# Earlier loading of the compression weights on the sync queue, with the block-building step moved later and the small parameter loads re-sequenced

A Trainium2 kernel in raw Bass, reviewed for correctness before it was run.

## The reference

~~~python
import math
import jax
import jax.numpy as jnp
from jax import lax
import numpy as np
D_MODEL = 1024
BATCH = 1
SEQ = 256
DEPTH = 1
MEM_LEN = 256
NSA_HEAD_DIM = 64
NSA_WIDTH = D_MODEL // 2
NSA_HEADS = NSA_WIDTH // NSA_HEAD_DIM
NSA_KV_GROUPS = 2
NSA_Q_PER_KV = NSA_HEADS // NSA_KV_GROUPS
CMP_BLOCK = 32
CMP_STRIDE = 16
CMP_HIDDEN = 2 * NSA_HEAD_DIM
SLC_BLOCK = 64
SLC_TOPN = 16
SLC_QBLOCK = 64
WIN = 512
WIN_QBLOCK = 128
FORCE_SCORE = 1e4
HG_DK = 128
HG_DV = HG_DK
HG_HEADS = (D_MODEL - NSA_WIDTH) // HG_DK
HG_CHUNK = 64
XA_HEADS = 4
XA_HEAD_DIM = D_MODEL // XA_HEADS
PEER_HEADS = 8
PEER_NKEYS = 128
PEER_N_EXPERTS = PEER_NKEYS * PEER_NKEYS
PEER_DKEY = 128
PEER_TOPK = 16
PEER_TOKEN_BLOCK = 128
IN_SPLITS = (NSA_WIDTH,) + (NSA_KV_GROUPS * NSA_HEAD_DIM,) * 6 + (NSA_HEADS * 3,) + (HG_HEADS * HG_DK, HG_HEADS * HG_DK, HG_HEADS * HG_DV, HG_HEADS * HG_DV)
IN_COLS = sum(IN_SPLITS)
LN_EPS = 1e-5
NEG_INF = -1e30
DEEPNORM_ALPHA = (2.0 * DEPTH) ** 0.25
DEEPNORM_BETA = (8.0 * DEPTH) ** -0.25
kernel_name = 'nsa_hgrn2_peer_deepnorm_hybrid'
def _layer_norm(x, g, b):
    xf = x.astype(jnp.float32)
    mu = jnp.mean(xf, axis=-1, keepdims=True)
    var = jnp.mean(jnp.square(xf - mu), axis=-1, keepdims=True)
    y = (xf - mu) * lax.rsqrt(var + LN_EPS)
    return (y * g.astype(jnp.float32) + b.astype(jnp.float32)).astype(x.dtype)
def _masked_softmax(s, mask):
    return jax.nn.softmax(jnp.where(mask, s, NEG_INF), axis=-1)
def _compress(blocks, pos_emb, w1, w2):
    b, nc, l, g, dh = blocks.shape
    h = (blocks + pos_emb[None, None, :, None, :]).transpose(0, 1, 3, 2, 4).reshape(b, nc, g, l * dh)
    return jax.nn.gelu(h @ w1) @ w2
def _nsa(q, k_cmp, v_cmp, k_slc, v_slc, k_win, v_win, gate_logits, cmp_pos, cmp_w1, cmp_w2):
    B, S = q.shape[0], q.shape[1]
    G, R, Dh = NSA_KV_GROUPS, NSA_Q_PER_KV, NSA_HEAD_DIM
    scale = Dh ** -0.5
    qg = q.reshape(B, S, G, R, Dh)
    pos = np.arange(S)
    n_cmp = (S - CMP_BLOCK) // CMP_STRIDE + 1
    cmp_idx = np.arange(n_cmp)[:, None] * CMP_STRIDE + np.arange(CMP_BLOCK)[None, :]
    kc = _compress(k_cmp[:, cmp_idx], cmp_pos[0], cmp_w1[0], cmp_w2[0])
    vc = _compress(v_cmp[:, cmp_idx], cmp_pos[1], cmp_w1[1], cmp_w2[1])
    cmp_valid = cmp_idx[:, -1][None, :] <= pos[:, None]
    s_cmp = jnp.einsum('bsgrd,bngd->bgrsn', qg, kc).astype(jnp.float32) * scale
    p_cmp = _masked_softmax(s_cmp, cmp_valid) * cmp_valid.any(-1)[:, None]
    o_cmp = jnp.einsum('bgrsn,bngd->bsgrd', p_cmp.astype(vc.dtype), vc)
    n_slc = S // SLC_BLOCK
    n_top = min(SLC_TOPN, n_slc)
    slc_start = np.arange(n_slc) * SLC_BLOCK
    cmp_start = np.arange(n_cmp) * CMP_STRIDE
    overlap = ((cmp_start[:, None] < slc_start[None, :] + SLC_BLOCK)
               & (cmp_start[:, None] + CMP_BLOCK > slc_start[None, :])).astype(np.float32)
    imp = jnp.einsum('bgrsn,nj->bsgj', p_cmp, jnp.asarray(overlap))
    cur = pos // SLC_BLOCK
    jb = np.arange(n_slc)
    forced = (jb[None] == 0) | (jb[None] == cur[:, None]) | (jb[None] == cur[:, None] - 1)
    future = jb[None] > cur[:, None]
    sel_score = jnp.where(future[None, :, None, :], -jnp.inf,
                          jnp.where(forced[None, :, None, :], FORCE_SCORE, imp))
    _, sel_idx = lax.top_k(sel_score, n_top)
    ks_b = k_slc.reshape(B, n_slc, SLC_BLOCK, G, Dh).transpose(0, 3, 1, 2, 4)
    vs_b = v_slc.reshape(B, n_slc, SLC_BLOCK, G, Dh).transpose(0, 3, 1, 2, 4)
    nqb = S // SLC_QBLOCK
    q_blocks = qg.reshape(B, nqb, SLC_QBLOCK, G, R, Dh).swapaxes(0, 1)
    i_blocks = sel_idx.reshape(B, nqb, SLC_QBLOCK, G, n_top).swapaxes(0, 1)
    p_blocks = jnp.asarray(pos.reshape(nqb, SLC_QBLOCK))
    b_ix = jnp.arange(B)[:, None, None, None]
    g_ix = jnp.arange(G)[None, None, :, None]
    def slc_block(args):
        qb, ib, pb = args
        kg = ks_b[b_ix, g_ix, ib]
        vg = vs_b[b_ix, g_ix, ib]
        s = jnp.einsum('bqgrd,bqgnld->bqgrnl', qb, kg).astype(jnp.float32) * scale
        key_pos = ib[..., None] * SLC_BLOCK + jnp.arange(SLC_BLOCK)
        ok = (key_pos <= pb[None, :, None, None, None])[:, :, :, None]
        s = jnp.where(ok, s, NEG_INF)
        p = jax.nn.softmax(s.reshape(B, SLC_QBLOCK, G, R, n_top * SLC_BLOCK), axis=-1).reshape(s.shape)
        return jnp.einsum('bqgrnl,bqgnld->bqgrd', p.astype(vg.dtype), vg)
    o_slc = lax.map(slc_block, (q_blocks, i_blocks, p_blocks)).swapaxes(0, 1).reshape(B, S, G, R, Dh)
    nwb = S // WIN_QBLOCK
    band = np.arange(nwb)[:, None] * WIN_QBLOCK + np.arange(WIN + WIN_QBLOCK)[None, :]
    key_pos_w = band - WIN
    q_pos_w = pos.reshape(nwb, WIN_QBLOCK)
    win_ok = ((key_pos_w[:, None, :] <= q_pos_w[:, :, None])
              & (key_pos_w[:, None, :] > q_pos_w[:, :, None] - WIN)
              & (key_pos_w[:, None, :] >= 0))
    pad = ((0, 0), (WIN, 0), (0, 0), (0, 0))
    kband = jnp.pad(k_win, pad)[:, band].swapaxes(0, 1)
    vband = jnp.pad(v_win, pad)[:, band].swapaxes(0, 1)
    qw = qg.reshape(B, nwb, WIN_QBLOCK, G, R, Dh).swapaxes(0, 1)
    def win_block(args):
        qb, kb, vb, mb = args
        s = jnp.einsum('bqgrd,bkgd->bgrqk', qb, kb).astype(jnp.float32) * scale
        p = _masked_softmax(s, mb[None, None, None])
        return jnp.einsum('bgrqk,bkgd->bqgrd', p.astype(vb.dtype), vb)
    o_win = lax.map(win_block, (qw, kband, vband, jnp.asarray(win_ok))).swapaxes(0, 1).reshape(B, S, G, R, Dh)
    gates = jax.nn.sigmoid(gate_logits.astype(jnp.float32)).reshape(B, S, G, R, 3).astype(q.dtype)
    o = gates[..., 0:1] * o_cmp + gates[..., 1:2] * o_slc + gates[..., 2:3] * o_win
    return o.reshape(B, S, NSA_WIDTH)
def _hgrn2(q, f_logits, i, g, lower_bound, norm_w):
    B, S = q.shape[0], q.shape[1]
    H, Dk, Dv, C = HG_HEADS, HG_DK, HG_DV, HG_CHUNK
    nc = S // C
    lb = lower_bound[None, None]
    f = lb + (1.0 - lb) * jax.nn.sigmoid(f_logits.astype(jnp.float32).reshape(B, S, H, Dk))
    k = 1.0 - f
    log_f = jnp.log(f)
    def chunks(a, d):
        return a.astype(jnp.float32).reshape(B, nc, C, H, d).transpose(1, 0, 3, 2, 4)
    causal = np.tril(np.ones((C, C), dtype=bool))[None, None, :, :, None]
    def step(state, inp):
        qc, kc, vc, gc = inp
        b = jnp.cumsum(gc, axis=2)
        decay = jnp.exp(jnp.where(causal, b[:, :, :, None, :] - b[:, :, None, :, :], -jnp.inf))
        attn = jnp.einsum('bhtd,bhsd,bhtsd->bhts', qc, kc, decay)
        o = jnp.einsum('bhts,bhse->bhte', attn, vc) + jnp.einsum('bhtd,bhde->bhte', qc * jnp.exp(b), state)
        b_last = b[:, :, -1:, :]
        new_state = (jnp.exp(b_last[:, :, 0, :])[..., None] * state
                     + jnp.einsum('bhsd,bhse->bhde', kc * jnp.exp(b_last - b), vc))
        return new_state, o
    state0 = jnp.zeros((B, H, Dk, Dv), jnp.float32)
    _, o = lax.scan(step, state0, (chunks(q, Dk), chunks(k, Dk), chunks(i, Dv), chunks(log_f, Dk)))
    o = o.transpose(1, 0, 3, 2, 4).reshape(B, S, H, Dv)
    o = o * lax.rsqrt(jnp.mean(jnp.square(o), axis=-1, keepdims=True) + LN_EPS) * norm_w.astype(jnp.float32)
    o = o * jax.nn.silu(g.astype(jnp.float32).reshape(B, S, H, Dv))
    return o.reshape(B, S, H * Dv).astype(q.dtype)
def _hybrid_mixer(x, w_in, cmp_pos, cmp_w1, cmp_w2, lower_bound, norm_w, w_out):
    B, S, _ = x.shape
    h = x @ w_in
    offs = [int(o) for o in np.cumsum(IN_SPLITS)[:-1]]
    q_a, kc, vc, ks, vs, kw, vw, gate_a, q_b, f_b, i_b, g_b = jnp.split(h, offs, axis=-1)
    def kv(a):
        return a.reshape(B, S, NSA_KV_GROUPS, NSA_HEAD_DIM)
    o_a = _nsa(q_a.reshape(B, S, NSA_HEADS, NSA_HEAD_DIM), kv(kc), kv(vc), kv(ks), kv(vs), kv(kw), kv(vw),
               gate_a, cmp_pos, cmp_w1, cmp_w2)
    o_b = _hgrn2(q_b, f_b, i_b, g_b, lower_bound, norm_w)
    return jnp.concatenate([o_a, o_b], axis=-1) @ w_out
def _memory_cross_attention(x, mem, wq, wkv, wo):
    B, S, _ = x.shape
    M = mem.shape[1]
    q = (x @ wq).reshape(B, S, XA_HEADS, XA_HEAD_DIM)
    kvm = (mem @ wkv).reshape(B, M, 2, XA_HEADS, XA_HEAD_DIM)
    k, v = kvm[:, :, 0], kvm[:, :, 1]
    s = jnp.einsum('bshd,bmhd->bhsm', q, k).astype(jnp.float32) * XA_HEAD_DIM ** -0.5
    p = jax.nn.softmax(s, axis=-1)
    o = jnp.einsum('bhsm,bmhd->bshd', p.astype(v.dtype), v).reshape(B, S, XA_HEADS * XA_HEAD_DIM)
    return o @ wo
def _peer(x, wq, sub_keys, down, up):
    B, S, D = x.shape
    T = B * S
    t = x.reshape(T, D)
    qry = (t @ wq).reshape(T, PEER_HEADS, 2, PEER_DKEY // 2)
    s = jnp.einsum('thcd,hcnd->thcn', qry, sub_keys).astype(jnp.float32)
    s1, i1 = lax.top_k(s[:, :, 0], PEER_TOPK)
    s2, i2 = lax.top_k(s[:, :, 1], PEER_TOPK)
    cand_s = (s1[..., :, None] + s2[..., None, :]).reshape(T, PEER_HEADS, PEER_TOPK * PEER_TOPK)
    cand_i = (i1[..., :, None] * PEER_NKEYS + i2[..., None, :]).reshape(T, PEER_HEADS, PEER_TOPK * PEER_TOPK)
    top_s, top_pos = lax.top_k(cand_s, PEER_TOPK)
    expert = jnp.take_along_axis(cand_i, top_pos, axis=-1)
    gate = jax.nn.softmax(top_s, axis=-1)
    nb = T // PEER_TOKEN_BLOCK
    E = PEER_HEADS * PEER_TOPK
    def block(args):
        tb, eb, gb = args
        a = jax.nn.gelu(jnp.einsum('ted,td->te', down[eb], tb).astype(jnp.float32), approximate=False)
        return jnp.einsum('te,ted->td', (a * gb).astype(up.dtype), up[eb])
    out = lax.map(block, (t.reshape(nb, PEER_TOKEN_BLOCK, D), expert.reshape(nb, PEER_TOKEN_BLOCK, E),
                          gate.reshape(nb, PEER_TOKEN_BLOCK, E)))
    return out.reshape(B, S, D)
def setup_inputs(seed: int = 0) -> dict:
    key = jax.random.key(seed)
    ks = jax.random.split(key, 18)
    def nrm(k, shape, scale):
        return jax.random.normal(k, shape, jnp.float32) * scale
    D = D_MODEL
    return {
        'x': nrm(ks[0], (BATCH, SEQ, D), 1.0),
        'mem': nrm(ks[1], (BATCH, MEM_LEN, D), 1.0),
        'w_in': nrm(ks[2], (DEPTH, D, IN_COLS), D ** -0.5),
        'cmp_pos': nrm(ks[3], (DEPTH, 2, CMP_BLOCK, NSA_HEAD_DIM), 0.1),
        'cmp_w1': nrm(ks[4], (DEPTH, 2, CMP_BLOCK * NSA_HEAD_DIM, CMP_HIDDEN), (CMP_BLOCK * NSA_HEAD_DIM) ** -0.5),
        'cmp_w2': nrm(ks[5], (DEPTH, 2, CMP_HIDDEN, NSA_HEAD_DIM), CMP_HIDDEN ** -0.5),
        'hgrn_lb_logits': nrm(ks[6], (DEPTH + 1, HG_HEADS, HG_DK), 0.5),
        'hgrn_norm_w': 1.0 + nrm(ks[7], (DEPTH, HG_HEADS, HG_DV), 0.02),
        'w_out': nrm(ks[8], (DEPTH, D, D), D ** -0.5 * DEEPNORM_BETA),
        'xa_wq': nrm(ks[9], (DEPTH, D, D), D ** -0.5),
        'xa_wkv': nrm(ks[10], (DEPTH, D, 2 * D), D ** -0.5),
        'xa_wo': nrm(ks[11], (DEPTH, D, D), D ** -0.5 * DEEPNORM_BETA),
        'peer_wq': nrm(ks[12], (DEPTH, D, PEER_HEADS * PEER_DKEY), D ** -0.5),
        'peer_subkeys': nrm(ks[13], (DEPTH, PEER_HEADS, 2, PEER_NKEYS, PEER_DKEY // 2), (PEER_DKEY // 2) ** -0.5),
        'peer_down': nrm(ks[14], (DEPTH, PEER_N_EXPERTS, D), D ** -0.5),
        'peer_up': nrm(ks[15], (DEPTH, PEER_N_EXPERTS, D), DEEPNORM_BETA),
        'ln_g': 1.0 + nrm(ks[16], (DEPTH, 3, D), 0.02),
        'ln_b': nrm(ks[17], (DEPTH, 3, D), 0.02),
    }
def reference(x, mem, w_in, cmp_pos, cmp_w1, cmp_w2, hgrn_lb_logits, hgrn_norm_w, w_out,
              xa_wq, xa_wkv, xa_wo, peer_wq, peer_subkeys, peer_down, peer_up, ln_g, ln_b):
    lower_bounds = jnp.cumsum(jax.nn.softmax(hgrn_lb_logits.astype(jnp.float32), axis=0), axis=0)
    for l in range(DEPTH):
        mix = _hybrid_mixer(x, w_in[l], cmp_pos[l], cmp_w1[l], cmp_w2[l], lower_bounds[l], hgrn_norm_w[l], w_out[l])
        x = _layer_norm(DEEPNORM_ALPHA * x + mix, ln_g[l, 0], ln_b[l, 0])
        xa = _memory_cross_attention(x, mem, xa_wq[l], xa_wkv[l], xa_wo[l])
        x = _layer_norm(DEEPNORM_ALPHA * x + xa, ln_g[l, 1], ln_b[l, 1])
        ff = _peer(x, peer_wq[l], peer_subkeys[l], peer_down[l], peer_up[l])
        x = _layer_norm(DEEPNORM_ALPHA * x + ff, ln_g[l, 2], ln_b[l, 2])
    return x
_drawn_inputs = setup_inputs
def setup_inputs(seed=0):
    import zlib
    import numpy as np
    out = dict(_drawn_inputs(seed))
    spreads = {}
    factors = {'hgrn_norm_w': 3.239}
    for name, (base, spread) in spreads.items():
        noise = np.random.default_rng([zlib.crc32(name.encode()), seed]).standard_normal(out[name].shape)
        drawn = base * np.exp(spread * noise) if base else spread * noise
        out[name] = jnp.asarray(drawn.astype(out[name].dtype))
    for name, factor in factors.items():
        out[name] = (out[name] * factor).astype(out[name].dtype)
    return out
~~~

## The kernel before

This version passed the check below.

Parts that the change does not touch are left out, as marked.

~~~python
import numpy as np
import concourse.bass as bass
import concourse.mybir as mybir
FP32 = mybir.dt.float32
F32R = mybir.dt.float32r
BF16 = mybir.dt.bfloat16
F16 = mybir.dt.float16
U32 = mybir.dt.uint32
U16 = mybir.dt.uint16
ACT = mybir.ActivationFunctionType
ALU = mybir.AluOpType
AX = mybir.AxisListType
P = 128
D = 1024
S = 256
NT = S // P
KD = D // P
HD = 64
NH = 8
G = 2
REP = NH // G
CB, CS = 32, 16
NC = (S - CB) // CS + 1
HH = 4
XH = 4
PH = 8
TOPK = 16
NK = 128
E_TILES = NK * NK // P
ALPHA = 2.0 ** 0.25
EPS = 1e-5
VG = 2 * P + 3 * NH
RUNS = [("kc", "T", 0, 1), ("vc", "T", 0, 1), ("ks", "T", 0, 1), ("kw", "T", 0, 1), ("q", "T", 0, 4),
        ("vg", "R", 0, 1), ("hq", "T", 0, HH), ("hf", "T", 0, HH), ("hv", "R", 0, 1), ("hg", "R", 0, 1),
        ("mk", "T", 0, KD), ("mv", "R", 0, 1), ("wo", "R", 0, 2), ("mv", "R", 1, 1), ("xq", "T", 0, KD),
        ("xo", "R", 0, 2), ("pq", "T", 0, KD)]
CROSS_TILES = [(0, 0), (1, 0), (0, 2), (0, 4), (0, 6), (1, 2), (1, 4), (1, 6)]
JOINT = 3
def plan():
    tiles, at, use = [], {}, 0
    for name, kind, i0, count in RUNS:
        at.setdefault(name, len(tiles))
        for i in range(i0, i0 + count):
# ... lines 44 to 50 left out
            else:
                cols = VG if name == "vg" else 512
                per = D // cols
                k = 0
# ... lines 55 to 60 left out
TILES, AT, USES = plan()
N1 = len(TILES)
DEPTH = 4
EARLY = 8
LAST = 4
RING = 5
GATE_SCALE = 2.0 ** 15
HALF = E_TILES // 2
TOK = 8
GROUPS = S // TOK
VECTOR_READS = ("wo", "xo")
# ... lines 72 to 80 left out
TAKEN, TAKEN_ALL = consumers()
# ... lines 82 to 90 left out
BANK, BEFORE = banks()
FIRST_HALVES = [n for n, (name, *_, last, use) in enumerate(TILES) if name in VECTOR_READS and last]
UNITS = []
for pair in range(REP // 2):
    UNITS += [(b, pair, t) for b in range(2) for t in range(NT)] + [(2, pair, 0)]
XU = len(UNITS)
def order():
    out = []
    n = 0
    def gemm(k):
        nonlocal n
        for _ in range(k):
            out.append(("gemm", n))
            if AT["hf"] <= n < AT["hf"] + HH:
                out.append(("decay", n - AT["hf"]))
            n += 1
    def bare(k):
        nonlocal n
        for _ in range(k):
            out.append(("bare", n))
            if AT["hf"] <= n < AT["hf"] + HH:
                out.append(("decay", n - AT["hf"]))
            n += 1
    gemm(4)
    out.append(("blocks", 0))
    gemm(AT["hq"] - 4)
    out += [("hidden", 0), ("scores", 0)]
    gemm(1)
    out.append(("gelu", 0))
    gemm(1)
    last = XU - 1
    for u in range(last + 1):
        out.append(("weigh", u))
        if u < 2:
            gemm(1)
        else:
            out.append(("feed_lo", n - 1))
        bare(1)
        if u >= 2:
            out.append(("level", (u - 2, 0)))
        out.append(("turn_probs", u))
        if u < last:
            out.append(("scores", u + 1))
        if u == 0:
# ... lines 135 to 138 left out
        bare(1)
        assert u != 1 or n == AT["hv"]
        if u == 0:
            out.append(("feed_lo", n - 1))
# ... lines 143 to 147 left out
    out.append(("feed_lo", n - 1))
    gemm(1)
    out += [("level", (8, 0)), ("read_out", 0)]
    gemm(1)
    out += [("read_out", 1), ("rms", 0), ("rms", 1)]
    gemm(1)
    out += [("turn", 0), ("turn_lo", 0)]
    gemm(1)
    out += [("turn", 1), ("turn_lo", 1)]
    gemm(AT["wo"] - n)
    gemm(KD - JOINT)
    joint = range(n, n + JOINT)
    n += JOINT
# ... lines 161 to 165 left out
    out += [("feed_lo", m) for m in late[1:]]
    assert n == AT["xq"]
    gemm(AT["xq"] - n)
    for stage in range(XH + 3):
        gemm(2 if stage < XH else 1)
        out += [(what, stage - lag) for lag, what in ((3, "cross_turn"), (2, "cross_values"), (1, "cross_probs"),
                                                      (0, "cross_scores")) if 0 <= stage - lag < XH]
    gemm(AT["pq"] - JOINT - n)
    joint = range(n, n + JOINT)
    n += JOINT
    out += [("joint", joint[0]), ("norm", (1, 0))] + [("feed", m) for m in joint]
    out += [("norm", (1, 1)), ("turn", 4), ("turn", 5), ("turn_lo", 4), ("turn_lo", 5)] + [("feed_lo", m) for m in joint]
    gemm(1)
    for h in range(PH):
        gemm(min(1, N1 - n))
        out.append(("route", h))
    return out
ORDER = order()
DOWN, UP = N1, N1 + E_TILES
ALL = N1 + 2 * E_TILES
POOL_FROM, POOL_TO = N1 - 4, N1 + 24
DECODE = 8
# ... lines 188 to 198 left out
SLOT_BEFORE, ARRIVED = slots()
# ... lines 200 to 225 left out
TABLE_ORDER = table_order()
# ... lines 227 to 235 left out
def build(nc, a):
    from contextlib import ExitStack
    ctx = ExitStack()
    with ctx:
# ... lines 240 to 248 left out
        def ps(name, shape, dt=FP32):
            return ctx.enter_context(nc.psum_tensor(name, shape, dt))
        def sem(name):
            return ctx.enter_context(nc.semaphore(name))
# ... lines 253 to 267 left out
        H = sb("H", [P, E_TILES, S])
# ... lines 269 to 324 left out
        kT = [sb(f"kT{i}", [P, S]) for i in range(2)]
        vg = sb("vg", [P, NT, VG])
        gate = sb("gate", [P, NT, 3 * NH])
        kv_at = place["at"]
        kvc = sb("kvc", [P, 2, S])
        kcp = sb("kcp", [P, 2, G, S])
        blk = sb("blk", [P, 2, CB // 2, 32])
        pick = sb("pick", [P, 2 * G * NC])
        parts = sb("parts", [P, P])
        place["at"] = max(place["at"], kv_at + 8192)
        x_tok = sb("x_tok", [P, NT, D], at=kv_at)
        w1_at = place["at"]
        w1 = sb("w1", [P, 2, CB // 2, P])
        x1 = sb("x1", [P, NT, D], at=w1_at)
        xo = sb("xo", [P, NT, D], at=w1_at + 8192)
        w2 = sb("w2", [P, 2, HD])
        pos = sb("pos", [P, 2, CB // 2])
        hx = sb("hx", [P, 2 * G * NC])
        hy = sb("hy", [P, 2 * G * NC])
# ... lines 344 to 358 left out
        hq_at = place["at"]
        hq = sb("hq", [P, HH, S])
        oh = sb("oh", [P, NT, 512], at=hq_at)
        QF = sb("QF", [P, HH, S])
        KB = sb("KB", [P, HH, S])
# ... lines 364 to 370 left out
        hg = sb("hg", [P, NT, 512])
        norm_w = sb("norm_w", [P, 512])
        stats = sb("stats", [P, NT, 2, 6])
        mv = sb("mv", [P, NT, 2])
# ... lines 375 to 379 left out
        stats2 = sb("stats2", [P, NT, 2, 6], at=route_at)
        mv2 = sb("mv2", [P, NT, 2], at=route_at + 128)
        std2 = sb("std2", [P, NT, HH], at=route_at + 192)
        rstd2 = sb("rstd2", [P, NT, HH], at=route_at + 256)
        psG = [ps(f"psG{i}", [P, 512]) for i in range(2)]
        psS = ps("psS", [P, 1024])
        psT = ps("psT", [P, 1024])
        psO = ps("psO", [P, 1024])
        psM = psO[:, 512:1024]
        bank = (psG[0][:], psG[1][:], psO[:, 0:512], psO[:, 512:1024], psS[:, 0:512], psS[:, 512:1024])
        raw_in = [sem(f"raw_in{i}") for i in range(EARLY)]
        hi_done, lo_done, lo_pool, tile_used = sem("hi_done"), sem("lo_done"), sem("lo_pool"), sem("tile_used")
        x_in = [sem(f"x_in{i}") for i in range(4)]
        first_in = [sem(f"first_in{i}") for i in range(2)]
        first_hi, first_lo = sem("first_hi"), sem("first_lo")
        mem_in, const_in, comp_in = sem("mem_in"), sem("const_in"), sem("comp_in")
        rec_in, xtok_in, subk_in, ln_in = sem("rec_in"), sem("xtok_in"), sem("subk_in"), sem("ln_in")
        shift_in, out_done = sem("shift_in"), sem("out_done")
        mask_in = sem("mask_in")
        split_hi, split_lo = sem("split_hi"), sem("split_lo")
        act_took, dve_took = sem("act_took"), sem("dve_took")
        took = (act_took, dve_took)
        blocks_ready, hidden_done, parts_ready, hidden_out, tanh_done, gelu_ready = (
            sem("blocks_ready"), sem("hidden_done"), sem("parts_ready"), sem("hidden_out"), sem("tanh_done"),
            sem("gelu_ready"))
        cmp_done, cmp_out = sem("cmp_done"), sem("cmp_out")
        s_done, max_done, exp_done, weighed, turned, probsT_ready, pv_done = (
            sem("s_done"), sem("max_done"), sem("exp_done"), sem("weighed"), sem("turned"), sem("probsT_ready"),
            sem("pv_done"))
        pair_hi, pair_lo = sem("pair_hi"), sem("pair_lo")
        lb_exp, lb_max = sem("lb_exp"), sem("lb_max")
        att_zero, decay_ready, level_done, level_merged, factors_ready = (
            sem("att_zero"), sem("decay_ready"), sem("level_done"), sem("level_merged"), sem("factors_ready"))
        off_ready, read_done, read_out_ready, var_ready, std_ready, rec_ready = (
            sem("off_ready"), sem("read_done"), sem("read_out_ready"), sem("var_ready"), sem("std_ready"),
            sem("rec_ready"))
        turn_done, turn_hi, turn_lo = sem("turn_done"), sem("turn_hi"), sem("turn_lo")
# ... lines 417 to 434 left out
        TURNED = (1, 2, 4, 6, 8, 10)
        def pair_of(p):
            return (p_hi[:], p_lo[:]) if p == 0 else (o_hi[:, 2:4, :], o_lo[:, 2:4, :])
        def cross_half(h):
            return slice(h % 2 * 512, h % 2 * 512 + 512)
        @block.sync
        def _(sp):
            for i in range(4):
                part = slice(2 * i, 2 * i + 2)
                sp.dma_start(xT[:, part, :], a["xT"][:, part, :]).then_inc(x_in[i], 16)
                if i % 2 == 0:
                    half = slice(i * D // 4, (i + 2) * D // 4)
                    sp.dma_start(raw[0][:, half], a["w_stream"][0][:, half]).then_inc(first_in[i // 2], 16)
            for n in range(1, ALL):
                if SLOT_BEFORE[n] is not None:
                    sp.wait_ge(tile_used, SLOT_BEFORE[n] + 1)
                src = a["w_stream"][n] if n < DOWN else a["down"][n - DOWN] if n < UP else a["up"][n - UP]
                sp.dma_start(raw[slot(n)][:], src).then_inc(raw_in[slot(n)], 16)
                if n == 16:
                    sp.dma_start(memT[:], a["memT"]).then_inc(mem_in, 16)
            for t in range(NT):
                for c, ready in ((0, half_ready), (1, norm_ready)):
                    cols = slice(c * 512, (c + 1) * 512)
                    sp.wait_ge(ready, 2 * NT + t + 1)
                    sp.dma_start(a["out"][t * P:(t + 1) * P, cols], x2[:, t, cols]).then_inc(out_done, 16)
            sp.wait_ge(out_done, 16 * 2 * NT)
        @block.gpsimd
        def _(pool):
            for dst, name in ((ident, "ident"), (identb, "identb"), (causal, "causal"),
                              (cmp_mask, "cmp_mask"), (cmp_any, "cmp_any")):
                pool.dma_start(dst[:], a[name]).then_inc(const_in, 16)
            pool.dma_start(lb[:, 0:2, :], a["lb"]).then_inc(rec_in, 16)
            pool.memset(att[:], 0.0).then_inc(att_zero, 1)
            pool.wait_ge(lo_done, 3)
            pool.dma_start(norm_w[:], a["norm_w"].broadcast_to([P, 512])).then_inc(rec_in, 16)
            for dst, name in ((pos, "pos"), (w1, "w1"), (w2, "w2")):
                pool.dma_start(dst[:], a[name]).then_inc(comp_in, 16)
            pool.wait_ge(act_took, 2)
            for g in range(G):
                for par in range(2):
                    pool.dma_start(kcp[par * HD:(par + 1) * HD, :, g, 0:S - par],
                                   kvc[g * HD:(g + 1) * HD, :, par:S]).then_inc(shift_in, 16)
            pool.wait_ge(hidden_done, 1)
            pool.dma_start(level_mask[:], a["level_mask"]).then_inc(mask_in, 16)
            pool.dma_start(x_tok[:], a["x_tok"]).then_inc(xtok_in, 16)
            for i, name in enumerate(("ln_g", "ln_b")):
                pool.dma_start(ln_gb[:, i, :], a[name][0:1, :].broadcast_to([P, D])).then_inc(ln_in, 16)
            pool.wait_ge(norm_ready, NT)
            for i, name in enumerate(("ln_g", "ln_b")):
                pool.dma_start(ln_gb[:, i, :], a[name][1:2, :].broadcast_to([P, D])).then_inc(ln_in, 16)
            pool.dma_start(subk[:], a["subk"]).then_inc(subk_in, 16)
            for dst, name in ((iota16, "iota16"), (iota, "iota")):
                pool.dma_start(dst[:], a[name]).then_inc(subk_in, 16)
            for n in range(POOL_FROM, POOL_TO):
                pool.wait_ge(hi_done, n + 1)
                pool.tensor_tensor(lo[slot(n)][:], raw[slot(n)][:], hi[n % DEPTH][:].bitcast(FP32), ALU.subtract)\
                    .then_inc(lo_pool, 1)
            pool.wait_ge(h_out, E_TILES)
            for i, name in enumerate(("ln_g", "ln_b")):
                pool.dma_start(ln_last[:, i, :], a[name][2:3, :].broadcast_to([P, D])).then_inc(ln_in, 16)
        @block.scalar
        def _(act):
# ... lines 497 to 501 left out
            def take(n):
# ... lines 503 to 506 left out
                if kind == "T":
# ... lines 508 to 511 left out
                    if name == "pq" and i == 0:
                        act.wait_ge(cross_turned, XH)
                    dst = {"kc": kvc[:, 0, :], "vc": kvc[:, 1, :], "ks": kT[0][:], "kw": kT[1][:],
                           "q": qT[:, i % REP, :], "hq": hq[:, i % HH, :], "mk": xk[:, i, :], "xq": xq[:, i, :],
                           "pq": qryT[:, i, :]}[name]
                    act.activation(dst, src, ACT.Copy).then_inc(act_took, 1)
                    return
                for t in range(NT):
                    src = bank[BANK[use + t]]
                    if name == "mv" and i == 0 and t == 0:
                        act.wait_ge(silu_ready, NT)
                    if name == "vg":
                        act.activation(vg[:, t, 0:2 * P], src[:, 0:2 * P], ACT.Copy)
                        act.activation(vg[:, t, 2 * P:VG], src[:, 2 * P:VG], ACT.Tanh, scale=0.5).then_inc(act_took, 1)
                    elif name == "hv":
                        act.activation(hv[:, t, :], src, ACT.Copy).then_inc(act_took, 1)
# ... lines 528 to 575 left out
            for i in range(4):
                part = slice(2 * i, 2 * i + 2)
                act.wait_ge(x_in[i], 16)
                act.activation(o_hi[:, part, :], xT[:, part, :], ACT.Copy).then_inc(split_hi, 1)
                if i % 2 == 0:
                    half = slice(i * D // 4, (i + 2) * D // 4)
# ... lines 582 to 683 left out
        def _(dve):
            step = Steps(dve, dve_step)
            def rest(n):
# ... lines 687 to 689 left out
                dve.tensor_tensor(lo[slot(n)][:], raw[slot(n)][:], hi[n % DEPTH][:].bitcast(FP32), ALU.subtract)\
                    .then_inc(lo_done, 1)
            def add_residual(n, tokens=range(NT)):
                name, kind, i, k0, m, cols, first, last, use = TILES[n]
# ... lines 694 to 714 left out
            def normalize(w, t, z, m, sd, rs, gb):
                dve.wait_ge(ln_in, 32 * (w + 1))
                for half, ready in ((slice(0, D // 2), half_ready), (slice(D // 2, D), norm_ready)):
                    step(dve.scalar_tensor_tensor(out=z[:, half], in0=z[:, half], scalar=m[:, t, 0:1], in1=gb[:, 0, half],
                                                  op0=ALU.subtract, op1=ALU.mult))
# ... lines 720 to 725 left out
            def max_unit(u):
                b, g, t, heads, keys = unit(u)
                dve.wait_ge(s_done, u + 1)
                if b == 2:
# ... lines 730 to 737 left out
                    step.wait()
                    dve.tensor_tensor(cmp_s[:], cmp_s[:], row_max[:].unsqueeze(2).broadcast_to([P, heads, NC]),
                                      ALU.subtract).then_inc(max_done, 1)
                    return
# ... lines 742 to 753 left out
            def cross_combine(h):
# ... lines 755 to 759 left out
                dve.tensor_tensor(xo[:, :, h * width:(h + 1) * width],
                                  psO[:, cross_half(h)].rearrange("p (t d) -> p t d", d=width),
                                  coef[:, 0:NT].unsqueeze(2).broadcast_to([P, NT, width]), ALU.mult)\
                    .then_inc(cross_combined, 1)
            def weigh(u):
# ... lines 765 to 776 left out
                mine = gate[:].rearrange("p t (g r c) -> p g t r c", g=G, c=3)[:, :, :, pair * 2:pair * 2 + 2, col]
                if b == 2:
                    by = coef[:].rearrange("p (g t j) -> p g t j", g=G, t=NT)
                    step(dve.tensor_tensor(by, by, mine, ALU.mult))
                    step.wait()
                    step(dve.tensor_tensor(by, by, cmp_any[:].unsqueeze(1).unsqueeze(3).broadcast_to([P, G, NT, 2]), ALU.mult))
                else:
                    by = coef[:, 0:heads].rearrange("p (g j) -> p g j", g=G)
                    step(dve.tensor_tensor(by, by, mine[:, :, t, :], ALU.mult))
                step.wait()
                dve.tensor_tensor(p3, p3, coef[:, 0:heads].unsqueeze(2).broadcast_to([P, heads, keys]), ALU.mult)\
                    .then_inc(weighed, 1)
            def gather(p):
                dve.wait_ge(pair_hi, p + 1)
                high, low = pair_of(p)
                dve.tensor_tensor(low, psO[:, 0:512].rearrange("p (j n) -> p j n", n=S), high.bitcast(FP32), ALU.subtract)\
                    .then_inc(pair_lo, 1)
            def lower_bound():
                dve.wait_ge(rec_in, 32)
                step(dve.tensor_tensor(lb[:, 4, :], lb[:, 0, :], lb[:, 1, :], ALU.max))
                step.wait()
                dve.tensor_tensor(lb[:, 2:4, :], lb[:, 0:2, :], lb[:, 4, :].unsqueeze(1).broadcast_to([P, 2, HH]),
                                  ALU.subtract).then_inc(lb_max, 1)
                dve.wait_ge(lb_exp, 1)
                step(dve.tensor_tensor(lb[:, 4, :], lb[:, 2, :], lb[:, 3, :], ALU.add))
                step.wait()
                step(dve.reciprocal(lb[:, 5, :], lb[:, 4, :]))
                step.wait()
                step(dve.tensor_tensor(lb[:, 6, :], lb[:, 2, :], lb[:, 5, :], ALU.mult))
                step.wait()
                step(dve.tensor_scalar(lb[:, 5, :], lb[:, 6, :], -0.5, 0.5, ALU.mult, ALU.add))
                step.wait()
                step(dve.tensor_tensor(lb[:, 7, :], lb[:, 6, :], lb[:, 5, :], ALU.add))
                step.wait()
            for i in range(4):
                part = slice(2 * i, 2 * i + 2)
                dve.wait_ge(split_hi, i + 1)
                dve.tensor_tensor(o_lo[:, part, :], xT[:, part, :], o_hi[:, part, :].bitcast(FP32), ALU.subtract)\
                    .then_inc(split_lo, 1)
                if i % 2 == 0:
                    half = slice(i * D // 4, (i + 2) * D // 4)
                    dve.wait_ge((first_hi, hi_done)[i // 2], 1)
                    dve.tensor_tensor(lo[0][:, half], raw[0][:, half], hi[0][:, half].bitcast(FP32), ALU.subtract)\
                        .then_inc((first_lo, lo_done)[i // 2], 1)
            for n in range(1, DEPTH):
                rest(n)
            LOWEST = -3.0e38
            def route(h):
# ... lines 825 to 838 left out
                for t, c in lists:
                    step.wait(found[t, c])
                    step(dve.max_index(ranked_i[:, t * PH + h, c, 8:16], unit_m[:, t, c, 8:16], unit_w[:, t, c, :]))
                summed = [step(dve.tensor_tensor(unit_c[:, t], unit_m[:, t, 0, :].unsqueeze(2).broadcast_to([P, TOPK, TOPK]),
                                                 unit_m[:, t, 1, :].unsqueeze(1).broadcast_to([P, TOPK, TOPK]), ALU.add))
                          for t in range(NT)]
                cand = [unit_c[:, t].rearrange("p a b -> p (a b)") for t in range(NT)]
# ... lines 846 to 859 left out
                    step.wait(found[t])
                    step(dve.max_index(at[t][:, 8:16], best[t][:, 8:16], unit_v[:, t, :]))
            for what, i in ORDER:
                if what == "gemm":
                    if TILES[i][0] in VECTOR_READS:
                        add_residual(i)
                    rest(i + DEPTH)
                    if i == AT["hq"]:
                        dve.wait_ge(act_took, TAKEN[TILES[AT["vg"]][8] + 1][1])
                        step(dve.tensor_scalar(gate[:], vg[:, :, 2 * P:VG], 1.0, 0.5, ALU.add, ALU.mult))
                elif what == "blocks":
                    lower_bound()
                    dve.memset(blk[:, :, :, G * NC:32], 0.0)
                    dve.wait_ge(const_in, 16 * 5)
                    dve.tensor_tensor(pick[:].rearrange("p (v n) -> p v n", v=2),
                                      ident[:].rearrange("p (v h n) -> p v h n", v=2, h=2)[:, :, 0, 0:G * NC],
                                      ident[:].rearrange("p (v h n) -> p v h n", v=2, h=2)[:, :, 1, 0:G * NC], ALU.add)
                    dve.wait_ge(shift_in, 16 * 4)
                    dve.wait_ge(comp_in, 48)
                    for kv in range(2):
                        for g in range(G):
                            src = kcp[:, kv, g, :]
                            src = bass.AP(tensor=src.tensor, offset=src.offset,
                                          ap=[list(src.ap[0]), [2, CB // 2], [CS, NC]])
                            last = dve.tensor_tensor(blk[:, kv, :, g * NC:(g + 1) * NC], src,
                                                     pos[:, kv, :].unsqueeze(2).broadcast_to([P, CB // 2, NC]),
                                                     ALU.add)
                    last.then_inc(blocks_ready, 1)
                elif what == "gelu":
                    dve.wait_ge(hidden_out, 1)
                    step(dve.tensor_tensor(hy[:], hx[:], hx[:], ALU.mult))
                    step.wait()
                    step(dve.tensor_tensor(hy[:], hy[:], hx[:], ALU.mult))
                    step.wait()
                    dve.scalar_tensor_tensor(out=hy[:], in0=hy[:], scalar=0.044715, in1=hx[:],
                                             op0=ALU.mult, op1=ALU.add).then_inc(hidden_out, 1)
                    dve.wait_ge(tanh_done, 1)
                    step(dve.tensor_scalar(hz[:], hy[:], 1.0, 0.5, ALU.add, ALU.mult))
                    step.wait()
                    dve.tensor_tensor(hz[:], hz[:], hx[:], ALU.mult).then_inc(gelu_ready, 1)
                elif what == "route":
                    if i == 0:
                        dve.wait_ge(subk_in, 48)
                    route(i)
                elif what == "feed_lo":
                    rest(i + DEPTH)
                    if i == AT["hv"]:
                        dve.wait_ge(split_hi, 5)
                        dve.tensor_tensor(b_lo[:], memT[:], b_hi[:].bitcast(FP32), ALU.subtract)\
                            .then_inc(split_lo, 1)
                elif what == "silu":
                    dve.wait_ge(act_took, TAKEN[TILES[AT["hg"]][8] + i][1])
                    step(dve.scalar_tensor_tensor(out=hg[:, i, :], in0=hg_t[:, i, :], scalar=1.0, in1=hg[:, i, :],
                                                  op0=ALU.add, op1=ALU.mult))
                    step.wait()
                    dve.scalar_tensor_tensor(out=hg[:, i, :], in0=hg[:, i, :], scalar=0.5, in1=norm_w[:],
                                             op0=ALU.mult, op1=ALU.mult).then_inc(silu_ready, 1)
                elif what == "scores":
                    max_unit(i)
                elif what == "weigh":
                    weigh(i)
                elif what == "gather":
                    gather(i)
                elif what == "cross_scores":
                    cross_maxima(i)
                elif what == "cross_values":
                    cross_combine(i)
                elif what == "cross_turn":
                    dve.wait_ge(cross_hi, i + 1)
                    dve.tensor_tensor(b_lo[:, 2 * i:2 * i + 2, :], psT[:, 512:1024].rearrange("p (k c) -> p k c", c=S),
                                      b_hi[:, 2 * i:2 * i + 2, :].bitcast(FP32), ALU.subtract).then_inc(cross_lo, 1)
                elif what == "decay":
                    dve.wait_ge(act_took, TAKEN[TILES[AT["hf"] + i][8]][1])
                    f = Fa[:, i * S:(i + 1) * S]
                    step(dve.tensor_scalar(f, f, lb[:, 5, i:i + 1], lb[:, 7, i:i + 1], ALU.mult, ALU.add))
                    step.wait()
                    step(dve.tensor_scalar(KB[:, i, :], f, -1.0, 1.0, ALU.mult, ALU.add))
                    step.wait()
                    dve.tensor_tensor(QF[:, i, :], f, hq[:, i, :], ALU.mult).then_inc(decay_ready, 1)
                elif what == "level" and i[0] < 8:
                    j, t = i
                    dve.wait_ge(level_done, 2 * j + t + 1)
                    if j == 0:
                        dve.wait_ge(att_zero, 1)
                        dve.wait_ge(mask_in, 16)
                    else:
                        dve.wait_ge(level_merged, 2 * j + t - 1)
# ... lines 947 to 949 left out
                    else:
                        dve.copy_predicated(att[:, :, t, :],
                                            level_mask[:, j, :].bitcast(U16).unsqueeze(1).broadcast_to([P, HH, P]),
                                            psM.rearrange("p (n t) -> p n t", t=P)).then_inc(level_merged, 1)
                    if t == 1 and j >= 1:
                        L = 1 << (j - 1)
# ... lines 956 to 963 left out
                        k2 = KB[:].rearrange("p h t -> p (h t)").rearrange("p (n b l) -> p n b l", b=2, l=L)[:, :, 0, :]
                        dve.tensor_tensor(q2, q2, fe[:, :, 0].unsqueeze(2).broadcast_to([P, n, L]), ALU.mult)
                        dve.tensor_tensor(k2, k2, fe[:, :, 1].unsqueeze(2).broadcast_to([P, n, L]), ALU.mult)
                        dve.tensor_tensor(F2[:, 0:n], fe[:, :, 0], fe[:, :, 1], ALU.mult).then_inc(factors_ready, 1)
                elif what == "rms":
# ... lines 969 to 981 left out
                    step.wait()
                    dve.tensor_tensor(o3, o3, rs.unsqueeze(2).broadcast_to([P, HH, P]), ALU.mult).then_inc(rec_ready, 1)
                elif what == "turn_lo":
                    t = i % 2
                    dst, rounded = (o_lo, o_hi) if i < 4 else (b_lo, b_hi)
                    for b in range(2) if i >= 2 else (1,):
                        dve.wait_ge(turn_hi, TURNED[i] + (b - 1 if i >= 2 else 0))
                        dve.tensor_tensor(dst[:, 4 * b:4 * b + 4, t * P:(t + 1) * P],
                                          (psO if i in (2, 4) else (psS, psT)[t])[:, b * 512:(b + 1) * 512]
                                          .rearrange("p (k c) -> p k c", c=P),
                                          rounded[:, 4 * b:4 * b + 4, t * P:(t + 1) * P].bitcast(FP32), ALU.subtract)\
                            .then_inc(turn_lo, 1)
                elif what == "norm":
                    w, t = i
                    add_residual((AT["wo"] + KD, AT["pq"])[w] - 1, (t,))
                    step.wait()
                    variance(t, stats, mv)
# ... lines 999 to 1103 left out
        def _(pe):
# ... lines 1105 to 1108 left out
            def lo_wait(n):
                if POOL_FROM <= n < POOL_TO:
                    pe.wait_ge(lo_pool, n - POOL_FROM + 1)
                else:
                    pe.wait_ge(lo_done, n + 1 if n < POOL_FROM else n + 1 - (POOL_TO - POOL_FROM))
            def gemm(n):
                name, kind, i, k0, m, cols, first, last, use = TILES[n]
                act_hi_t, act_lo_t = (b_hi, b_lo) if name in ("mk", "mv", "xo", "pq") else (o_hi, o_lo)
# ... lines 1117 to 1140 left out
                if kind == "T":
                    wh = hi[s][:].rearrange("p (k c) -> p k c", c=P)
                    wl = lo[slot(n)][:].rearrange("p (k c) -> p k c", c=P)
                    for k in range(KD):
                        if turned_in and k % 4 == 0:
                            pe.wait_ge(turn_lo, turned_in - 1 + k // 4)
                        if n == 0 and k % 4 == 0:
                            pe.wait_ge((first_lo, lo_done)[k // 4], 1)
                        if n == 0 and k % 2 == 0:
                            pe.wait_ge(split_lo, k // 2 + 1)
# ... lines 1151 to 1182 left out
            def scores(u):
                b, g, t, heads, keys = unit(u)
                if u == 0:
                    pe.wait_ge(const_in, 16 * 5)
                    pe.wait_ge(act_took, TAKEN[TILES[AT["vg"]][8] + 1][1])
                if b == 2:
                    pe.wait_ge(cmp_out, 1)
# ... lines 1190 to 1204 left out
                for group in range(G):
                    both = psS[:, group * 512:(group + 1) * 512].rearrange("p (j n) -> p j n", n=S)
                    mm = pe.matmul(both[:, :, keys - P:keys], identb[:], causal[:].unsqueeze(1).broadcast_to([P, 2, P]),
                                   start=False, stop=True)
                mm.then_inc(s_done, 1)
# ... lines 1210 to 1225 left out
            def values(u):
# ... lines 1227 to 1232 left out
                if b == 2:
                    for group in range(G):
                        rows = slice(group * HD, (group + 1) * HD)
                        mm = pe.matmul(acc[rows].rearrange("p j (t n) -> p t j n", t=NT), vcmp[:, rows],
                                       probsT[0:NC, group * 512:(group + 1) * 512].rearrange("p (t j n) -> p t j n", t=NT, j=2),
                                       start=False, stop=True)
                else:
                    for kb in range(t + 1):
                        for group in range(G):
                            rows = slice(group * HD, (group + 1) * HD)
                            both = probsT[:, 0:heads * (t + 1) * P].rearrange("p (g j k n) -> p g j k n", g=G, j=2, n=P)
                            mm = pe.matmul(acc[rows, :, t * P:(t + 1) * P], vg[:, kb, b * P + group * HD:b * P + (group + 1) * HD],
                                           both[:, group, :, kb, :], start=first and kb == 0, stop=False)
                mm.then_inc(pv_done, 1)
            def cross_scores(h):
                pe.wait_ge(act_took, TAKEN[TILES[AT["xq"] + 2 * h + 1][8]][1])
                if h >= 2:
                    pe.wait_ge(cross_exp, h - 1)
# ... lines 1251 to 1278 left out
                mm.then_inc(cross_valued, 1)
            def cross_turn(h):
                pe.wait_ge(cross_combined, h + 1)
                if h:
                    pe.wait_ge(cross_lo, h)
                for kk in range(2):
                    k = 2 * h + kk
                    for t in range(NT):
                        mm = pe.transpose(psT[:, 512 + kk * S + t * P:512 + kk * S + (t + 1) * P],
                                          xo[:, t, k * P:(k + 1) * P], ident[:])
                mm.then_inc(cross_out, 1)
            for what, i in ORDER:
                if what in ("gemm", "bare"):
                    gemm(i)
                elif what == "joint":
                    joint(i)
                elif what == "hidden":
                    pe.wait_ge(blocks_ready, 1)
                    for m in range(CB // 4):
                        for q in range(4):
                            kv, k = q // 2, q % 2 * CB // 4 + m
                            mm = pe.matmul(psM[32 * q:32 * (q + 1), 0:P], blk[:, kv, k, :], w1[:, kv, k, :],
                                           start=m == 0, stop=m == CB // 4 - 1)
                    mm.then_inc(hidden_done, 1)
                elif what == "gelu":
                    pe.wait_ge(parts_ready, 1)
                    pe.matmul(psM[:, P:P + 2 * G * NC], parts[:], pick[:], start=True, stop=True)\
                        .then_inc(hidden_done, 1)
                elif what == "compressed":
                    pe.wait_ge(gelu_ready, 1)
                    for g in range(G):
                        pe.matmul(psM[g * HD:(g + 1) * HD, 192:192 + NC], w2[:, 0, :],
                                  hz[:, g * NC:(g + 1) * NC], start=True, stop=True)
                    for g in range(G):
                        mm = pe.matmul(psM[0:NC, 256 + g * HD:256 + (g + 1) * HD],
                                       hz[:, (G + g) * NC:(G + g + 1) * NC], w2[:, 1, :], start=True, stop=True)
                    mm.then_inc(cmp_done, 1)
                elif what == "scores":
# ... lines 1317 to 1329 left out
                elif what == "level":
# ... lines 1331 to 1338 left out
                    for h in range(HH):
# ... lines 1340 to 1345 left out
                        else:
                            mm = pe.matmul(psM[:, h * P:(h + 1) * P], KB[:, h, t * P:(t + 1) * P],
                                           (hq if j == 0 else QF)[:, h, t * P:(t + 1) * P], start=True, stop=True)
                    mm.then_inc(level_done, 1)
                elif what == "read_out":
# ... lines 1351 to 1361 left out
                elif what == "route":
                    if i == 0:
                        pe.wait_ge(subk_in, 48)
                        pe.wait_ge(cross_combined, XH)
                    pe.wait_ge(act_took, TAKEN[TILES[AT["pq"] + i][8]][1])
                    for u in range(i * NT, (i + 1) * NT):
                        if u >= 4:
# ... lines 1369 to 1502 left out
def kernel(x, mem, w_in, cmp_pos, cmp_w1, cmp_w2, hgrn_lb_logits, hgrn_norm_w, w_out,
# ... lines 1504 to 1530 left out
    aps = {k: nc.dram_tensor(f"in_{k}", v.shape, mybir.dt.from_np(v.dtype), kind="ExternalInput").ap()
           for k, v in arrays.items()}
    aps["out"] = nc.dram_tensor("out_x", (S, D), FP32, kind="ExternalOutput").ap()
# ... lines 1534 to 1537 left out
~~~

## The change

The change takes the large compression weight `w1` off the GpSimd queue and loads it in four pieces on the sync queue, interleaved with stream tiles 3 to 6 under its own semaphore `w1_in`. The GpSimd queue no longer holds its small loads behind `lo_done`: `pos` and `w2` go out at once, and `norm_w`, which is needed only at the silu step, follows the shifted key/value copies. Building the compression blocks moves from after tile 3 to just before the `vg` tiles, so the vector engine can prepare stream tiles 8 to 11 (the `vg` tiles and the first `hq` tile) without stalling on those copies. The waits move to the points of use: one load for the lower bound, two for the blocks, `norm_w` at silu and `w1` at the hidden matmuls.

~~~diff
--- before.py
+++ after.py
@@ -110,11 +110,11 @@
             out.append(("bare", n))
             if AT["hf"] <= n < AT["hf"] + HH:
                 out.append(("decay", n - AT["hf"]))
             n += 1
-    gemm(4)
+    gemm(AT["vg"])
     out.append(("blocks", 0))
-    gemm(AT["hq"] - 4)
+    gemm(AT["hq"] - n)
     out += [("hidden", 0), ("scores", 0)]
     gemm(1)
     out.append(("gelu", 0))
     gemm(1)
@@ -394,9 +394,9 @@
         first_hi, first_lo = sem("first_hi"), sem("first_lo")
         mem_in, const_in, comp_in = sem("mem_in"), sem("const_in"), sem("comp_in")
         rec_in, xtok_in, subk_in, ln_in = sem("rec_in"), sem("xtok_in"), sem("subk_in"), sem("ln_in")
         shift_in, out_done = sem("shift_in"), sem("out_done")
-        mask_in = sem("mask_in")
+        mask_in, w1_in = sem("mask_in"), sem("w1_in")
         split_hi, split_lo = sem("split_hi"), sem("split_lo")
         act_took, dve_took = sem("act_took"), sem("dve_took")
         took = (act_took, dve_took)
         blocks_ready, hidden_done, parts_ready, hidden_out, tanh_done, gelu_ready = (
@@ -449,8 +449,11 @@
                 if SLOT_BEFORE[n] is not None:
                     sp.wait_ge(tile_used, SLOT_BEFORE[n] + 1)
                 src = a["w_stream"][n] if n < DOWN else a["down"][n - DOWN] if n < UP else a["up"][n - UP]
                 sp.dma_start(raw[slot(n)][:], src).then_inc(raw_in[slot(n)], 16)
+                if 3 <= n < 7:
+                    kv, part = (n - 3) // 2, slice((n - 3) % 2 * CB // 4, ((n - 3) % 2 + 1) * CB // 4)
+                    sp.dma_start(w1[:, kv, part, :], a["w1"][:, kv, part, :]).then_inc(w1_in, 16)
                 if n == 16:
                     sp.dma_start(memT[:], a["memT"]).then_inc(mem_in, 16)
             for t in range(NT):
                 for c, ready in ((0, half_ready), (1, norm_ready)):
@@ -464,17 +467,16 @@
                               (cmp_mask, "cmp_mask"), (cmp_any, "cmp_any")):
                 pool.dma_start(dst[:], a[name]).then_inc(const_in, 16)
             pool.dma_start(lb[:, 0:2, :], a["lb"]).then_inc(rec_in, 16)
             pool.memset(att[:], 0.0).then_inc(att_zero, 1)
-            pool.wait_ge(lo_done, 3)
-            pool.dma_start(norm_w[:], a["norm_w"].broadcast_to([P, 512])).then_inc(rec_in, 16)
-            for dst, name in ((pos, "pos"), (w1, "w1"), (w2, "w2")):
+            for dst, name in ((pos, "pos"), (w2, "w2")):
                 pool.dma_start(dst[:], a[name]).then_inc(comp_in, 16)
             pool.wait_ge(act_took, 2)
             for g in range(G):
                 for par in range(2):
                     pool.dma_start(kcp[par * HD:(par + 1) * HD, :, g, 0:S - par],
                                    kvc[g * HD:(g + 1) * HD, :, par:S]).then_inc(shift_in, 16)
+            pool.dma_start(norm_w[:], a["norm_w"].broadcast_to([P, 512])).then_inc(rec_in, 16)
             pool.wait_ge(hidden_done, 1)
             pool.dma_start(level_mask[:], a["level_mask"]).then_inc(mask_in, 16)
             pool.dma_start(x_tok[:], a["x_tok"]).then_inc(xtok_in, 16)
             for i, name in enumerate(("ln_g", "ln_b")):
@@ -791,9 +793,9 @@
                 high, low = pair_of(p)
                 dve.tensor_tensor(low, psO[:, 0:512].rearrange("p (j n) -> p j n", n=S), high.bitcast(FP32), ALU.subtract)\
                     .then_inc(pair_lo, 1)
             def lower_bound():
-                dve.wait_ge(rec_in, 32)
+                dve.wait_ge(rec_in, 16)
                 step(dve.tensor_tensor(lb[:, 4, :], lb[:, 0, :], lb[:, 1, :], ALU.max))
                 step.wait()
                 dve.tensor_tensor(lb[:, 2:4, :], lb[:, 0:2, :], lb[:, 4, :].unsqueeze(1).broadcast_to([P, 2, HH]),
                                   ALU.subtract).then_inc(lb_max, 1)
@@ -874,9 +876,9 @@
                     dve.tensor_tensor(pick[:].rearrange("p (v n) -> p v n", v=2),
                                       ident[:].rearrange("p (v h n) -> p v h n", v=2, h=2)[:, :, 0, 0:G * NC],
                                       ident[:].rearrange("p (v h n) -> p v h n", v=2, h=2)[:, :, 1, 0:G * NC], ALU.add)
                     dve.wait_ge(shift_in, 16 * 4)
-                    dve.wait_ge(comp_in, 48)
+                    dve.wait_ge(comp_in, 32)
                     for kv in range(2):
                         for g in range(G):
                             src = kcp[:, kv, g, :]
                             src = bass.AP(tensor=src.tensor, offset=src.offset,
@@ -907,8 +909,9 @@
                         dve.wait_ge(split_hi, 5)
                         dve.tensor_tensor(b_lo[:], memT[:], b_hi[:].bitcast(FP32), ALU.subtract)\
                             .then_inc(split_lo, 1)
                 elif what == "silu":
+                    dve.wait_ge(rec_in, 32)
                     dve.wait_ge(act_took, TAKEN[TILES[AT["hg"]][8] + i][1])
                     step(dve.scalar_tensor_tensor(out=hg[:, i, :], in0=hg_t[:, i, :], scalar=1.0, in1=hg[:, i, :],
                                                   op0=ALU.add, op1=ALU.mult))
                     step.wait()
@@ -1293,8 +1296,9 @@
                 elif what == "joint":
                     joint(i)
                 elif what == "hidden":
                     pe.wait_ge(blocks_ready, 1)
+                    pe.wait_ge(w1_in, 16 * 4)
                     for m in range(CB // 4):
                         for q in range(4):
                             kv, k = q // 2, q % 2 * CB // 4 + m
                             mm = pe.matmul(psM[32 * q:32 * (q + 1), 0:P], blk[:, kv, k, :], w1[:, kv, k, :],
~~~

## The check

The check is the build for the chip, then a run in the instruction-level simulator with its race detector on. The run must end, and the outputs must be finite and agree with the reference within bounds. The ways it can end:

A. it passes
B. a data race: two accesses to the same memory (SBUF, PSUM or DRAM) that nothing orders, a PSUM bank conflict among them
C. a semaphore race: a wait that different increments can meet, or an increment or clear that is not ordered with a wait and can change what the wait sees
D. deadlock or hang: instructions wait on each other for ever, whether the build finds the cycle, the simulator stops, or the run times out
E. NaN or inf turns up in an output or on the way
F. wrong values: finite, but they differ from the reference by more than the check allows
G. a read of memory that was never written or still holds another tile's data, or an access out of bounds
H. the build refuses the kernel: no space, an operand or instruction that the hardware rules do not allow, or a check of the builder such as low-precision accumulation
I. the chip stops the program with an error

## The review, before the run

**Tile order.** `vg` has 280 columns, so `D // cols` is 3 and it takes 3 tiles. Hence `AT["vg"]` = 8 and `AT["hq"]` = 11. The old order was 4 gemms, blocks, 7 gemms. The new one is 8, blocks, 3. `hidden` and `scores 0` still follow tile 10, so later asserts on `n` hold. The `blocks` step uses no PSUM, so bank rotation against `psM` does not move. The engines shown walk the same `ORDER`, and nothing visible in tiles 4 to 7 needs `blocks_ready`, so no cycle appears.

**w1 pieces.** For n = 3, 4, 5, 6, `kv` is 0, 0, 1, 1 and `part` is 0:8, 8:16, 0:8, 8:16. That covers all of `[P, 2, 16, P]` exactly once. Four DMAs give 64, and PE waits `w1_in, 16 * 4`, the full total, so completion order is irrelevant. The visible aliases of that region, `x1` and `xo`, are used much later. These issues wait on nothing that depends on PE reaching `hidden`.

**comp_in.** It now carries `pos` and `w2`, total 32, and DVE waits 32. PE reads `w2` behind `gelu_ready`, which DVE raises after that wait. A left-out wait for 48 would hang, but none is visible.

**Shift copies.** They still follow `act_took, 2`, and DVE waits for all 64. `x_tok`, which overlays `kvc`, `kcp` and part of `blk`, is still gated by `hidden_done`.

**norm_w.** Its visible reader is silu, which now has `dve.wait_ge(rec_in, 32)`. That is the total of the two DMAs on `rec_in`, so the read is covered.

**Dropping `lo_done, 3`.** `pos`, `w2` and `w1` can land earlier. They are bump-allocated with no earlier occupant visible, so the old wait looks like traffic shaping. The allocator lines are hidden, so a little risk remains.

**rec_in at 16, the least trusted place.** `lower_bound` now has `dve.wait_ge(rec_in, 16)` before reading `lb[:, 0:2, :]`. Two DMAs add to that semaphore: the `lb` load and the `norm_w` load, 16 each.

GpSimd issues `lb`, does the memset, issues `pos` and `w2`, waits `act_took, 2`, issues the four shift copies and then issues `norm_w`. It never waits for `lb` to complete. `act_took` reaches 2 when ScalarE has evacuated tiles 0 and 1, which has no visible dependence on `lb`.

Nothing holds `norm_w` until DVE has passed its wait either. DVE gets there only after the lo halves through tile 11, while `norm_w` may be issued after tile 1. Moving `blocks` later widens the window.

So the value 16 can come from `lb`, from `norm_w`, or from a mix of their engine completions. Sharing the GpSimd queue does not help. The Trainium skill's DMA page says that completions of separate DMAs are not ordered by their queue, and that two in-flight DMAs on one semaphore can satisfy a wait meant for the first.

The old wait for 32 was unambiguous because it was the total. The rest of the kernel keeps this discipline. `x_in` and `first_in` have one semaphore per load. `const_in` is waited at 80 even where only `ident` is needed. The later `ln_in` batch goes out behind `norm_ready`, which is raised after the earlier wait. Only `rec_in` now has a partial wait with a second unordered increment.

In practice `lb` is tiny and probably lands first, so the values would be right. A race detector that judges by ordering should still reject it. If it treats one queue's completions as FIFO, the kernel passes. A separate semaphore for `norm_w`, or a GpSimd wait on `rec_in, 16` before issuing it, would close the gap.

**Numerics, shapes, space.** Arithmetic is unchanged, and no SBUF or PSUM is added beyond one semaphore.

Chances: A 0.24, B 0.05, C 0.62, D 0.04, E 0.01, F 0.01, G 0.01, H 0.01, I 0.01.

Forecast: C

## The result

The version failed with a semaphore race.

~~~text
SemaphoreRace: DVE (I-2808) waits for semaphore $123 rec_in >= 16, which can be met by Pool (I-861) (incremented it to 16) and also by Pool (I-870) (incremented it to 32): on hardware the wait may pass after either.
~~~

## The repair

A later version passed the same check. Against the failing version:

~~~diff
--- before.py
+++ after.py
@@ -389,19 +389,19 @@
         bank = (psG[0][:], psG[1][:], psO[:, 0:512], psO[:, 512:1024], psS[:, 0:512], psS[:, 512:1024])
         raw_in = [sem(f"raw_in{i}") for i in range(EARLY)]
         hi_done, lo_done, lo_pool, tile_used = sem("hi_done"), sem("lo_done"), sem("lo_pool"), sem("tile_used")
         x_in = [sem(f"x_in{i}") for i in range(4)]
         first_in = [sem(f"first_in{i}") for i in range(2)]
         first_hi, first_lo = sem("first_hi"), sem("first_lo")
         mem_in, const_in, comp_in = sem("mem_in"), sem("const_in"), sem("comp_in")
         rec_in, xtok_in, subk_in, ln_in = sem("rec_in"), sem("xtok_in"), sem("subk_in"), sem("ln_in")
         shift_in, out_done = sem("shift_in"), sem("out_done")
-        mask_in, w1_in = sem("mask_in"), sem("w1_in")
+        mask_in, w1_in, norm_in = sem("mask_in"), sem("w1_in"), sem("norm_in")
         split_hi, split_lo = sem("split_hi"), sem("split_lo")
         act_took, dve_took = sem("act_took"), sem("dve_took")
         took = (act_took, dve_took)
         blocks_ready, hidden_done, parts_ready, hidden_out, tanh_done, gelu_ready = (
             sem("blocks_ready"), sem("hidden_done"), sem("parts_ready"), sem("hidden_out"), sem("tanh_done"),
             sem("gelu_ready"))
         cmp_done, cmp_out = sem("cmp_done"), sem("cmp_out")
         s_done, max_done, exp_done, weighed, turned, probsT_ready, pv_done = (
             sem("s_done"), sem("max_done"), sem("exp_done"), sem("weighed"), sem("turned"), sem("probsT_ready"),
@@ -469,19 +469,19 @@
             pool.dma_start(lb[:, 0:2, :], a["lb"]).then_inc(rec_in, 16)
             pool.memset(att[:], 0.0).then_inc(att_zero, 1)
             for dst, name in ((pos, "pos"), (w2, "w2")):
                 pool.dma_start(dst[:], a[name]).then_inc(comp_in, 16)
             pool.wait_ge(act_took, 2)
             for g in range(G):
                 for par in range(2):
                     pool.dma_start(kcp[par * HD:(par + 1) * HD, :, g, 0:S - par],
                                    kvc[g * HD:(g + 1) * HD, :, par:S]).then_inc(shift_in, 16)
-            pool.dma_start(norm_w[:], a["norm_w"].broadcast_to([P, 512])).then_inc(rec_in, 16)
+            pool.dma_start(norm_w[:], a["norm_w"].broadcast_to([P, 512])).then_inc(norm_in, 16)
             pool.wait_ge(hidden_done, 1)
             pool.dma_start(level_mask[:], a["level_mask"]).then_inc(mask_in, 16)
             pool.dma_start(x_tok[:], a["x_tok"]).then_inc(xtok_in, 16)
             for i, name in enumerate(("ln_g", "ln_b")):
                 pool.dma_start(ln_gb[:, i, :], a[name][0:1, :].broadcast_to([P, D])).then_inc(ln_in, 16)
             pool.wait_ge(norm_ready, NT)
             for i, name in enumerate(("ln_g", "ln_b")):
                 pool.dma_start(ln_gb[:, i, :], a[name][1:2, :].broadcast_to([P, D])).then_inc(ln_in, 16)
             pool.dma_start(subk[:], a["subk"]).then_inc(subk_in, 16)
@@ -904,19 +904,19 @@
                         dve.wait_ge(subk_in, 48)
                     route(i)
                 elif what == "feed_lo":
                     rest(i + DEPTH)
                     if i == AT["hv"]:
                         dve.wait_ge(split_hi, 5)
                         dve.tensor_tensor(b_lo[:], memT[:], b_hi[:].bitcast(FP32), ALU.subtract)\
                             .then_inc(split_lo, 1)
                 elif what == "silu":
-                    dve.wait_ge(rec_in, 32)
+                    dve.wait_ge(norm_in, 16)
                     dve.wait_ge(act_took, TAKEN[TILES[AT["hg"]][8] + i][1])
                     step(dve.scalar_tensor_tensor(out=hg[:, i, :], in0=hg_t[:, i, :], scalar=1.0, in1=hg[:, i, :],
                                                   op0=ALU.add, op1=ALU.mult))
                     step.wait()
                     dve.scalar_tensor_tensor(out=hg[:, i, :], in0=hg[:, i, :], scalar=0.5, in1=norm_w[:],
                                              op0=ALU.mult, op1=ALU.mult).then_inc(silu_ready, 1)
                 elif what == "scores":
                     max_unit(i)
                 elif what == "weigh":
~~~

## Which parts matter

Each of these was run through the same check:

- only the part of the repair at lines 398 to 398 (from `mask_in, w1_in = sem("mask_in"), sem("w1_in")`) of the failing version: failed with a semaphore race, as before
- the repair without its part at lines 478 to 478 (from `pool.dma_start(norm_w[:], a["norm_w"].broadcast_to([P, 512])).then_inc`) of the failing version: failed with a semaphore race, as before
- the repair without its part at lines 913 to 913 (from `dve.wait_ge(rec_in, 32)`) of the failing version: deadlocked ("DeadlockException: Deadlock detected! / simulate(): machine quiescent with 5 timeline(s) still parked — deadlock: /   core 0 I-1182: parked on SemWait { wait: SyncWait { sync_type: semaphore, id: 148, ant_name: Some("turned"), wait_mode: sem_ge_imm, wait_value: Some(8), wait_reg: None }, receive_overhead_ns: 4 }")

## Why

**The fault.** Two GpSimd DMAs add to `rec_in`: the `lb` load, `pool.dma_start(lb[:, 0:2, :], a["lb"]).then_inc(rec_in, 16)`, and the `norm_w` load, which ends in `.then_inc(rec_in, 16)`. Before the change the vector engine waited `dve.wait_ge(rec_in, 32)` in `lower_bound`. That is the sum of both, so the wait could pass only when both had landed. The change lowered it to `dve.wait_ge(rec_in, 16)`, left both loads on the semaphore, and put the wait for 32 at silu.

**How the message arises.** GpSimd issues `lb`, the memset, `pos` and `w2`. It then waits `act_took, 2`, issues four shift copies and issues `norm_w`. Counting from the `lb` load as I-861, one memset, two loads, one wait and four copies put the `norm_w` load at I-870. That matches the message, if each statement is one numbered instruction.

Nothing on that path waits for `lb` to land. Nothing makes `norm_w` wait for DVE to pass its wait either. DVE reaches `lower_bound` only after `rest` has run through tile 11, while `norm_w` needs only the first two takes by ScalarE. So either load's 16 can meet `rec_in >= 16`, which is what the tool reports. In the simulated run the order was benign: I-861 brought the value to 16 and I-870 to 32.

**What removes it.** Line 478, which moves `norm_w` to `.then_inc(norm_in, 16)`, removes the race. Without it the rest of the repair failed with a semaphore race as before, since `rec_in` still had two incrementers. Line 398 only declares `norm_in`. Alone it changed nothing, but the other two lines need the name.

Line 913, `dve.wait_ge(norm_in, 16)`, is not what removes the race, but it must go with line 478. Without it the run got as far as a deadlock. GpSimd's only visible increment of `rec_in` is now the `lb` load, early in its program, so the value ends at 16. Later in DVE's order, silu waits for 32, which never comes. DVE stops there and its later increments are not made.

The printed timeline is parked on `turned` at 8. The lines that join silu to that wait are left out, so that part of the chain is not shown.

**Cure or silence.** It is a cure. `rec_in` and `norm_in` now have one visible load each, and each wait on them asks for that load's full 16.

**Lines that did not have to change.** The repair leaves these untouched and the later version passed with them:
- the `w1` pieces and `w1_in`;
- `comp_in` at 32;
- the dropped `lo_done, 3` wait;
- the later `blocks` step;
- the new place of the `norm_w` load.

**Not settled.** Whether the wait for 16 with `norm_w` left in its old place would be reported is not run, though the same argument applies. Going back to a single wait for 32 in `lower_bound` should also remove the ambiguity; that too is not run.

## On a chip

The hazard is real on a chip: the Trainium skill's DMA page says that when two in-flight DMAs share a semaphore, early engine completions of one can fill the count meant for the other, and that stale reads were observed from this. Here DVE could then compute the lower bound from `lb` bytes that have not landed, giving wrong forget gates and no error. The code makes it unlikely, since `lb` is small and is issued well before `norm_w`, and no chip run is shown.

## The review in hindsight

The review forecast the right letter and named the right wait. The deciding step was to list every increment of `rec_in` and ask what holds the second one back: "GpSimd issues `lb`, does the memset, issues `pos` and `w2`, waits `act_took, 2`, issues the four shift copies and then issues `norm_w`. It never waits for `lb` to complete." It then checked the other side, that "Nothing holds `norm_w` until DVE has passed its wait either". The two together are the tool's complaint.

One point is untested, its second remedy, "a GpSimd wait on `rec_in, 16` before issuing it, would close the gap". That would protect the `lb` data, because `norm_w` could not count before `lb` had landed. It would still leave the `norm_w` increment unordered with DVE's wait, so the wait could find 16 or 32, and whether the checker would object is not known, since this remedy is not run. The first remedy, a separate semaphore for `norm_w`, is the one the repair used.

## What to carry to other kernels

When one wait for the total of several DMAs is split into smaller waits at the points of use, list every increment of that semaphore. For each wait for part of the total, check whether another load can count before the loads that the wait is meant for have landed; issue order on one queue does not rule that out. Giving the separately awaited load its own semaphore settled it here. Move the increment and its wait together: here moving one without the other left the race in place in one run and deadlocked in the other.
